# A change to a kernel

A Trainium2 kernel in raw Bass. Each change is traced through the code before it is run; then its result is given, and at the end why.

## The inputs

From the reference program:

~~~python
D_MODEL = 2048
BATCH = 1
SEQ = 256
DEPTH = 1
ALPHA = (2.0 * DEPTH) ** 0.25
BETA = (8.0 * DEPTH) ** -0.25
LN_EPS = 1e-5
RMS_EPS = 1e-5
SSD_D_INNER = 2 * D_MODEL
SSD_HEAD_DIM = 64
SSD_N_HEADS = SSD_D_INNER // SSD_HEAD_DIM
SSD_N_GROUPS = 8
SSD_HEADS_PER_GROUP = SSD_N_HEADS // SSD_N_GROUPS
SSD_D_STATE = 128
SSD_CONV_W = 4
SSD_CONV_DIM = SSD_D_INNER + 2 * SSD_N_GROUPS * SSD_D_STATE
SSD_CHUNK = 128
GLA_N_HEADS = 4
GLA_D_KEY = D_MODEL // 2
GLA_D_VALUE = D_MODEL
GLA_HEAD_K = GLA_D_KEY // GLA_N_HEADS
GLA_HEAD_V = GLA_D_VALUE // GLA_N_HEADS
GLA_GATE_RANK = 16
GLA_GATE_NORMALIZER = 16.0
GLA_CHUNK = 64
D_FF = 4 * D_MODEL
IN_SPLIT_SIZES = (SSD_D_INNER, SSD_CONV_DIM, SSD_N_HEADS, GLA_D_KEY, GLA_D_KEY, GLA_D_VALUE, GLA_D_VALUE, GLA_GATE_RANK, D_MODEL, D_MODEL)
D_IN_PROJ = SSD_D_INNER + SSD_CONV_DIM + SSD_N_HEADS + 2 * GLA_D_KEY + 2 * GLA_D_VALUE + GLA_GATE_RANK + 2 * D_MODEL
_first_inputs = first_inputs
DEPTH_2 = 2
GRID_W = 64
def setup_inputs(seed=0):
    out = dict(first_inputs(seed))
    for name, value in second_inputs(seed + 1).items():
        if name != "x":
            out[name + "_2"] = value
    return out
def setup_inputs(seed=0):
    import zlib
    import numpy as np
    out = dict(_drawn_inputs(seed))
    spreads = {}
    factors = {'norm_pre_2': 4.485,
     'norm_post_2': 6.879,
     'a_q_norm_2': 8.0,
     'a_k_norm_2': 8.0,
     'b_q_norm_2': 8.0,
     'b_kv_norm_2': 8.0,
     'c_rpb_2': 8.0}
    for name, (base, spread) in spreads.items():
        noise = np.random.default_rng([zlib.crc32(name.encode()), seed]).standard_normal(out[name].shape)
        drawn = base * np.exp(spread * noise) if base else spread * noise
        out[name] = __import__('jax').numpy.asarray(drawn.astype(out[name].dtype))
    for name, factor in factors.items():
        out[name] = (out[name] * factor).astype(out[name].dtype)
    return out
~~~

## The kernel

This version passes the check below. Parts that the changes do not touch are left out, as marked.

~~~python
from contextlib import ExitStack
import numpy as np
import concourse.bass as bass
import concourse.mybir as mybir
F32 = mybir.dt.float32
F32R = mybir.dt.float32r
ALU = mybir.AluOpType
ACT = mybir.ActivationFunctionType
AX = mybir.AxisListType.X
P = 128
S = 256
NT = S // P
# ... lines 13 to 43 left out
LAYERS = 2
HD = 128
A_H, A_KV, B_H, C_H = 8, 2, 4, 4
B_QL, B_KVL, B_ROPE = 512, 256, 64
GRID = 64
ROWS = S // GRID
# ... lines 50 to 62 left out
C2_K = C2_Q + C_H * HD
C2_V = C2_K + C_H * HD
C2_G = C2_V + C_H * HD
N_IN2 = C2_G + C_H * HD
DR = 2 * ROWS - 1
# ... lines 68 to 70 left out
HB = SSD_HG // 2
# ... lines 72 to 82 left out
class Tally:
# ... lines 84 to 92 left out
    def __getitem__(self, key):
        key = key if isinstance(key, tuple) else (key,)
        return self.sem, 1 if self.table is None else self.table[key]
# ... lines 96 to 103 left out
class Block:
    def __init__(self, number, first, weight, x0, kts, n, kind, info, every):
        self.number, self.first, self.weight, self.x0, self.kts, self.n = number, first, weight, x0, kts, n
        self.kind, self.info, self.every = kind, info, every
        self.half = number % 2
# ... lines 109 to 112 left out
        self.before, self.ends, self.flush = [], False, False
# ... lines 114 to 123 left out
def in_turn(blocks):
# ... lines 125 to 129 left out
    for b in blocks:
        for q in range(b.pieces):
# ... lines 132 to 135 left out
            if name is None:
# ... lines 137 to 141 left out
class Beside:
    def __init__(self, stages, sides):
        self.stages, self.coming, self.running = stages, list(sides), []
    def reach(self, p, every):
# ... lines 146 to 148 left out
        for one in list(self.running):
            while one[1] <= p:
# ... lines 151 to 154 left out
                one[1] = p + every if after is None else one[0] + after
# ... lines 156 to 164 left out
def rows(ap):
    return ap.rearrange("(t p) n -> p t n", p=P)
def row_of(w, n):
    return w.rearrange("(a n) -> a n", a=1).partition_broadcast(P)
def tokens(t):
    return slice(t * P, (t + 1) * P)
# ... lines 171 to 176 left out
def schedule(i):
    blocks, sides = [], []
    def block(weight, x0, kts, n, kind, *info, every=2):
        first = blocks[-1].last + 1 if blocks else 0
        blocks.append(Block(len(blocks), first, weight, x0, kts, n, kind, info, every))
        return blocks[-1]
    def beside(b, name, *info, at=None):
        sides.append((b.first + (b.every - 1 if at is None else at), name, info))
    def edge_of(n, last):
# ... lines 186 to 192 left out
        sides.append((b.last if b is last[-1] else last[-1].last, "edge", (n,)))
# ... lines 194 to 201 left out
    def into(col, every=1):
        return block(weight_at(w_in, col, BLK), 0, KT, BLK, "dram", "proj", col, every=every)
    w_dt, w_gk = weight_at(w_in, COL_DT, SSD_H), weight_at(w_in, COL_GK, GLA_R)
    block(lambda q: w_dt(q) + w_gk(q), 0, KT, SSD_H + GLA_R, "dram", "shared", 0).before = [("start",)]
# ... lines 206 to 222 left out
    beside(blocks[-1], "lower", at=0)
    upper = [KT + k if k < KT else k - KT for k in range(2 * KT)]
    for h in range(NB):
        b = block(weight_at(i["w_ssd_branch"][0], h * BLK, BLK), 0, 2 * KT, BLK, "ssd_branch", h, every=1)
# ... lines 227 to 250 left out
    for l in range(LAYERS):
        w_in2 = i["w_in_2"][l]
        def into2(col):
            return block(weight_at(w_in2, col, BLK), 0, KT, BLK, "dram", "proj2", col, l, every=1)
# ... lines 255 to 257 left out
        beside(b, "skew", l, at=10)
        block(weight_at(w_in2, C2_CQ, BLK), 0, KT, BLK, "latent_in", 0, l, every=1)
        def up_q(col, n):
            block(weight_at(i["b_w_uq_2"][l], col, n), KT + 8, B_QL // P, n, "dram", "latent", col, l, every=1)
        def up_kv(col):
            block(weight_at(i["b_w_ukv_2"][l], col, BLK), KT + 12, B_KVL // P, BLK, "dram", "latent",
# ... lines 264 to 289 left out
        edge_of(2 + l, blocks[-2:])
    blocks[-1].ends = True
    sides.sort(key=lambda one: one[0])
    return blocks, sides
def emit(nc, ctx, values, i, out):
    tallies = []
    def tally(name, step=1):
        tallies.append(Tally(nc, ctx, name, values, step))
        return tallies[-1]
# ... lines 299 to 304 left out
    def scratch(name, shape):
        return nc.dram_tensor(name, shape, F32, kind="Internal").ap()
# ... lines 307 to 311 left out
    drained = sb("stage", [P, 2, NT, BLK])
# ... lines 313 to 328 left out
    dram = {
        "proj": scratch("proj", [S, N_IN]),
        "shared": scratch("shared", [S, SSD_H + GLA_R]),
        "proj2": scratch("proj2", [S, N_IN2]),
        "latent": scratch("latent", [S, 2048]),
    }
    proj, proj2 = rows(dram["proj"]), rows(dram["proj2"])
    gated = rows(scratch("gated", [S, D]))
    heads_y = rows(scratch("heads_y", [S, SSD_IN]))
    heads_o = rows(scratch("heads_o", [S, D]))
    skew = scratch("skew", [C_H * DR, GRID, P])
    decays = scratch("decays", [NT * SSD_H, P])
    blocks, sides = schedule(i)
    places = [(b, q) for b in blocks for q in range(b.pieces)]
    landed = [tally(f"raw{n}_landed", 16) for n in range(RAW_RING)]
    split_hi = tally("split_hi")
    split_lo = tally("split_lo")
    summed = tally("summed")
    drain_act = tally("drain_act")
    drain_dve = tally("drain_dve")
    stored = [tally(f"stored{n}", 16) for n in range(2)]
# ... lines 350 to 355 stand in the diff
    out_done = tally("out_done", 16)
    start = stage("start")
    shared = stage("shared", "pe act dve pool")
    ssd = stage("ssd")
    turned = stage("turned")
    gla = stage("gla")
    merge = stage("merge")
    total_up = stage("total", "act dve")
    edge = stage("edge")
    tail = tally("tail")
    hidden = stage("hidden", "pe act dve")
    unit = stage("unit")
    post = stage("post", "act dve")
    def both_landed(b):
        return [stored[n][c.number] for n in range(2) for c in [last_store(b, n)] if c is not None]
    def last_store(b, half):
        done = [c for c in blocks[:b.number + 1] if c.half == half and c.kind in ("dram", "ssd_branch")]
        return done[-1] if done else None
    def store_before(b):
        return last_store(blocks[b.number - 1], b.half) if b.number else None
    def drained_by(b):
        return drain_dve[b.number] if b.own is None else edge.dve["sum", b.own, b.info[1], NT - 1]
    start_of = {}
    for b in blocks:
        start_of.setdefault((b.kind, *b.info), b)
    room = Room()
    xin = room(NT, D)
    room = Room()
    TAB = 10
# ... lines 385 to 436 left out
    junk = drained[:, :, :, :].rearrange("p a t n -> p (a t n)")
# ... lines 438 to 447 left out
    tok_of = lambda c: slice(c * GLA_C, (c + 1) * GLA_C)
    part_of = lambda c: slice((c % 2) * GLA_C, (c % 2 + 1) * GLA_C)
# ... lines 450 to 477 left out
    class Neighbour:
        def __init__(self):
            room = Room(work2)
            self.q, self.k, self.v, self.gate = room(NT, UW), room(NT, UW), room(NT, UW), room(NT, UW)
            self.qt, self.kt, self.pt = room(C_H, S), room(C_H, S), room(UNIT_H, S)
            self.bias, self.mask = room(NT, C_H * S), room(NT, S)
            self.probs = [four(self.q), four(self.k)]
    ga, la, lu, nu = Grouped(), Latents(), LatentUnit(), Neighbour()
    def tensor():
# ... lines 487 to 644 left out
        def latents(l):
            for n, at in ((1, 2), (0, 10)):
                x, _, w, tiles = la.parts[n]
                yield at
                for t in range(NT):
                    if n == 0:
                        pe.wait_ge(*unit.dve["latent_lo", l, 1, t])
                    pe.wait_ge(*unit.dve["latent", l, n, t])
                    turn(6 + t, x[:, t, :], tiles).then_inc(*unit.pe("latent", l, n, t))
        def turn_heads(key, source, banks, width, heads):
            for hh in range(heads):
                for t in range(NT):
                    op = pe.transpose(bank[banks[hh // 2]][0:width, (hh % 2) * S + t * P:(hh % 2) * S + (t + 1) * P],
                                      source(hh, t), ident[:, :])
            op.then_inc(*unit.pe(*key))
        def attend(key, at, parts, value, probs, pt, gate):
            yield at
            pe.wait_ge(*unit.act["kt", *key])
            for t in range(NT):
                for hh in range(UNIT_H):
                    o_ = bank[4 + 2 * t + hh // 2][:, (hh % 2) * S:(hh % 2 + 1) * S]
                    for n, (qf, kf) in enumerate(parts):
                        op = pe.matmul(o_, qf(hh)[:, tokens(t)], kf(hh), start=(n == 0), stop=(n == len(parts) - 1))
                op.then_inc(*unit.pe("scores", *key, t))
            def turn_probs(t):
                pe.wait_ge(*unit.act["exp", *key, t, 3])
                for hh in range(UNIT_H):
                    for kt in range(NT):
                        at = ((hh % 2) * NT + kt) * P
                        op = pe.transpose(bank[4 + hh // 2][:, at:at + P], probs[t][:, hh, kt * P:(kt + 1) * P],
                                          ident[:, :])
                op.then_inc(*unit.pe("turned_probs", *key, t))
            def times_values(t):
                pe.wait_ge(*unit.act["pt", *key, t])
                for hh in range(UNIT_H):
                    for kt in range(NT):
                        op = pe.matmul(bank[6 + t][:, hh * HD:(hh + 1) * HD], pt[:, hh, kt * P:(kt + 1) * P],
                                       value(hh, kt), start=(kt == 0), stop=(kt == NT - 1))
# ... lines 683 to 693 left out
            for t in range(NT):
                pe.wait_ge(*unit.dve["gated", *key, t])
                turn(6 + t, gate[:, t, :]).then_inc(*unit.pe("turned_out", *key, t))
# ... lines 697 to 719 left out
        def neighbour(l):
# ... lines 721 to 723 left out
            turn_heads(("q", *key), lambda h, t: nu.q[:, t, h * HD:(h + 1) * HD], (4, 5), HD, C_H)
            turn_heads(("k", *key), lambda h, t: nu.k[:, t, h * HD:(h + 1) * HD], (6, 7), HD, C_H)
            yield from attend(key, UNIT_STEP["scores"], [(lambda h: nu.qt[:, h, :], lambda h: nu.kt[:, h, :])],
                              lambda h, kt: nu.v[:, kt, h * HD:(h + 1) * HD], nu.probs, nu.pt, nu.gate)
        stages = {"start": at_start, "shared": ssd_shared, "ssd": ssd_group, "lower": turned_lower,
                  "gla_begin": gla_begin, "gla": gla_head, "heads_o": turn_heads_o, "sum_begins": nothing,
                  "edge": nothing, "skew": nothing, "latents": latents, "grouped": grouped,
                  "latent_unit": latent_unit, "neighbour": neighbour, "post_begins": nothing}
        def result(b):
            if b.kind == "gla_branch":
                j = b.info[0]
                for t in range(NT):
# ... lines 736 to 738 left out
                    turn(6 + t, merged[:, b.half, t, :]).then_inc(*merge.pe("turned", j, t))
            if b.kind == "hidden":
                f, j = b.info
                for t in range(NT):
                    if f or j:
                        pe.wait_ge(*hidden.dve["lo", *((f, j - 1) if j else (f - 1, NB - 1)), t])
                    pe.wait_ge(*drain_dve[b.number])
                    turn(6 + t, hid[:, b.half, t, :]).then_inc(*hidden.pe("turned", f, j, t))
        def factor_ready(b, q, ts):
# ... lines 748 to 751 left out
            if b.kind == "sum" and b.info[1] == 0 and q % 2 == 0:
# ... lines 753 to 757 left out
                if what[0] == "heads":
                    pe.wait_ge(*unit.dve["out_lo", what[1], *(("a", 0), ("a", 1), ("b", 0))[k], 1])
                if what[0] == "rest":
                    pe.wait_ge(*unit.dve["out_lo", what[1], "c", 0, 1])
            if b.kind == "ssd_branch" and b.info[0] == 0:
# ... lines 763 to 767 left out
            if b.kind == "gla_branch" and b.info[0] == 0 and q % 2 == 0:
                pe.wait_ge(*merge.dve["o_lo", 2 * k + 1])
            if b.kind == "dram" and b.info[0] == "latent" and b.info[1] in (0, 2 * BLK) and q == 0:
                pe.wait_ge(*unit.dve["latent_lo", b.info[2], 1 if b.info[1] else 0, 1])
        def stream():
            beside = Beside(stages, sides)
            for b, q, ts in in_turn(blocks):
# ... lines 775 to 779 left out
                if q == 0 and ts[0] == 0:
                    for name, *info in b.before:
                        for _ in stages[name](*info):
                            pass
                    if b.number >= 2:
                        pe.wait_ge(*drained_by(blocks[b.number - 2]))
# ... lines 786 to 788 left out
                for k in range(b.per):
                    xk = b.tile(q, k)
                    for t in ts:
                        a, z_ = q == 0 and k == 0, q == b.pieces - 1 and k == b.per - 1
                        o = bank[2 * b.half + t][:, 0:b.n]
# ... lines 794 to 801 left out
                if b.number and q == b.drain_at and not (blocks[b.number - 1].flush or blocks[b.number - 1].own is not None):
                    result(blocks[b.number - 1])
# ... lines 804 to 810 left out
    def scalar():
# ... lines 812 to 829 left out
        def log1p_exp(st, key, to, e, u):
# ... lines 831 to 833 left out
            A(to, u, ACT.Ln).then_inc(*st.act("ln", *key))
        def at_start():
            act.dma_start(ident[:, :], i["identity"]).then_inc(*load[0]("identity"))
            x = rows(i["x"][0])
# ... lines 838 to 844 left out
        def ssd_shared():
            yield 6
            act.wait_ge(*stored[0][0])
            act.dma_start(tri, i["causal"]).then_inc(*load[0]("tri"))
            act.dma_start(t_a, rows(dram["shared"])[:, :, 0:SSD_H]).then_inc(*load[0]("t_a"))
# ... lines 850 to 865 left out
            act.dma_start(decays, flat(t_b)).then_inc(*side_out("decays"))
        def ssd_group(g):
            if g == 0:
                all_stored(start_of["dram", "proj", COL_XBC])
                act.wait_ge(*side_out["decays"])
            else:
                all_stored(start_of["dram", "proj", COL_XBC + g * BLK])
                act.wait_ge(*ssd.pe["off", g - 1])
                act.wait_ge(*ssd.dve["squares", g - 1, 0])
            act.dma_start(uin[:, :, 0:CH], proj[:, :, COL_XBC + g * CH:COL_XBC + (g + 1) * CH]).then_inc(
                *load[0]("ssd", g))
            at = COL_BC + g * P
            act.dma_start(uin[:, :, CH:CH + P], proj[:, :, at:at + P]).then_inc(*load[0]("ssd", g))
            at += SSD_G * SSD_N
            act.dma_start(uin[:, :, CH + P:CH + 2 * P], proj[:, :, at:at + P]).then_inc(*load[0]("ssd", g))
            act.dma_start(flat(cw), i["conv"][g]).then_inc(*load[0]("ssd", g))
            act.dma_start(dec.rearrange("p t h n -> p t (h n)"),
                          bass.AP(decays.tensor, g * SSD_HG * P, [[0, P], [SSD_H * P, NT], [1, SSD_HG * P]])).then_inc(
                *load[2]("ssd", g))
            def conv(tiles):
                for c in tiles:
                    act.wait_ge(*ssd.dve["conv", g, CONV_W - 1, c])
                    A(cv[:, c, :], cv[:, c, :], ACT.Silu, bias=cw[:, c, CONV_W:CONV_W + 1]).then_inc(
# ... lines 889 to 904 left out
            for t, hb in DEC_PARTS:
                for h in range(hb * HB, (hb + 1) * HB):
                    op = A(dec[:, t, h, :], dec[:, t, h, :], ACT.Relu, bias=gt[:, CS + t, h:h + 1], scale=-1.0)
                op.then_inc(*ssd.act("lag", g, t, hb))
            for t, hb in DEC_PARTS:
                some = dec[:, t, hb * HB:(hb + 1) * HB, :]
                act.wait_ge(*ssd.act["lag", g, t, hb])
                A(some, some, ACT.Exp, scale=-1.0).then_inc(*ssd.act("dec", g, t, hb))
# ... lines 913 to 918 left out
            all_stored(start_of["dram", "proj", COL_Z + g * BLK])
            if g:
                act.wait_ge(*ssd.dve["out", g - 1])
            act.dma_start(z, proj[:, :, COL_Z + g * CH:COL_Z + (g + 1) * CH]).then_inc(*load[1]("ssd", g))
            act.dma_start(nw, row_of(i["ssd_norm_w"][0][g * CH:(g + 1) * CH], CH)).then_inc(*load[1]("ssd", g))
            yield SSD_STEP["x"]
            if g > SSD_UPPER:
                act.wait_ge(*side_out["heads_y", g - 1])
# ... lines 927 to 944 left out
            else:
                act.wait_ge(*ssd.dve["out", g])
                act.dma_start(heads_y[:, :, g * CH:(g + 1) * CH], xt).then_inc(*side_out("heads_y", g))
        def turned_lower():
# ... lines 949 to 951 left out
            act.wait_ge(*side_out["heads_y", SSD_G - 1])
# ... lines 953 to 955 left out
            all_stored(start_of["dram", "proj", COL_GATE])
            gate_of(s_gate, s_grow, 0, 0)
            end = start_of["ssd_branch", 0].first
# ... lines 959 to 969 left out
        def gla_begin():
            act.wait_ge(*ssd.dve["out", SSD_G - 1])
            act.wait_ge(*ssd.pe["off", SSD_G - 1])
            act.wait_ge(*side_out["heads_y", SSD_G - 1])
            act.dma_start(low, rows(dram["shared"])[:, :, SSD_H:SSD_H + GLA_R]).then_inc(*load[2]("low"))
            for to, name in ((tri64, "causal64"), (most, "most64"), (least, "least64")):
                act.dma_start(to, i[name]).then_inc(*load[2]("low"))
# ... lines 977 to 981 left out
        def gla_head(h):
# ... lines 983 to 985 left out
            all_stored(start_of["dram", "proj", COL_G])
            for to, at, n in ((g_q, COL_Q, GLA_K), (g_k, COL_K, GLA_K), (g_v, COL_V, GLA_V)):
                act.dma_start(to, proj[:, :, at + h * n:at + (h + 1) * n]).then_inc(*load[0]("gla", h))
# ... lines 989 to 996 left out
            all_stored(start_of["dram", "proj", COL_G + h * BLK])
            act.dma_start(g_g, proj[:, :, COL_G + h * GLA_V:COL_G + (h + 1) * GLA_V]).then_inc(*load[1]("gla", h))
# ... lines 999 to 1002 left out
            for c in (0, 2, 1):
                for kk in range(2):
                    at = slice(kk * S + c * GLA_C, kk * S + (c + 1) * GLA_C)
                    op = A(flat(e3)[:, at], bank[4][:, at], ACT.Exp, scale=-1.0, bias=last[:, kk, c:c + 1])
# ... lines 1007 to 1027 left out
            act.dma_start(heads_o[:, :, h * GLA_V:(h + 1) * GLA_V], g_o).then_inc(*side_out("heads_o", h))
        def turn_heads_o():
            act.wait_ge(*side_out["heads_o", GLA_H - 1])
# ... lines 1031 to 1035 left out
            begin = start_of["ssd_branch", NB - 1].first
# ... lines 1037 to 1043 left out
        def gate_of(gate, grow, j, which):
            at = COL_GATE + which * D + j * BLK
            act.dma_start(gate, proj[:, :, at:at + BLK]).then_inc(*mix_in[which](j))
# ... lines 1047 to 1052 left out
        def others(j):
            if j:
                act.wait_ge(*merge.dve["merged", j - 1, NT - 1])
            all_stored(start_of["ssd_branch", j])
            act.dma_start(other, gated[:, :, j * BLK:(j + 1) * BLK]).then_inc(*other_in(j))
            gate_of(m_gate, m_grow, j, 1)
        def sum_begins(n):
            if n == 0:
# ... lines 1061 to 1063 left out
                for t in range(NT):
                    act.dma_start(total[:, t, :], rows(i["x"][0])[:, t, :]).then_inc(*load[1]("total"))
# ... lines 1066 to 1076 left out
            if n == 0:
                act.wait_ge(*drain_dve[start_of["ssd_branch", NB - 1].number])
# ... lines 1079 to 1087 left out
        def edge_stage(n):
# ... lines 1089 to 1099 left out
            def send(t, chunk):
                act.wait_ge(*edge.dve["y", n, chunk])
                act.dma_start(rows(out[0])[:, t, :], total[:, t, :]).then_inc(*out_done(n - 1, t))
# ... lines 1103 to 1115 left out
            if n == 3:
                for m, (c, t) in enumerate(CHUNKS):
                    act.wait_ge(*edge.dve["y", n, m])
                    cols = slice(c * BLK, (c + 1) * BLK)
                    act.dma_start(rows(out[0])[:, t, cols], total[:, t, cols]).then_inc(*out_done(n - 1, m))
# ... lines 1121 to 1141 left out
        def make_skew(l):
            act.wait_ge(*edge.dve["zeros", l])
            for hh in range(C_H):
                act.dma_start(la.edge[hh * DR:(hh + 1) * DR, GRID - WIN_C:GRID - WIN_C + DC],
                              i["c_rpb_2"][l, hh, WIN_R - ROWS:WIN_R - ROWS + DR, :]).then_inc(*load[2]("edge", l))
            yield 4
            act.wait_ge(*load[2]["edge", l])
            act.dma_start(skew, wide(la.edge[0:C_H * DR, :].unsqueeze(1), [C_H * DR, GRID, P])).then_inc(
                *side_out("skew", l))
        def latents(l):
            act.dma_start(la.gq, row_of(i["b_q_norm_2"][l], B_QL)).then_inc(*load[0]("latents", l))
            act.dma_start(la.gkv, row_of(i["b_kv_norm_2"][l], B_KVL)).then_inc(*load[0]("latents", l))
            for n, at in ((1, 0), (0, 8)):
                x, _, w, tiles = la.parts[n]
                yield at
                act.wait_ge(*drain_act[start_of["latent_in", n, l].number])
                act.wait_ge(*drain_dve[start_of["latent_in", n, l].number])
# ... lines 1159 to 1164 left out
                for t in range(NT):
                    root_of(unit, (l, "latent", n, t), la.sq[:, 2 * n + t, :])
                yield at + 2
                for t in range(NT):
                    act.wait_ge(*unit.pe["latent", l, n, t])
                    high(6 + t, KT + 8 + 4 * n, t, tiles).then_inc(*unit.act("latent_hi", l, n, t))
        def out_of_banks(key, to, banks, width):
            heads = to.shape[1]
            act.wait_ge(*unit.pe[key])
            for h in range(0, heads, 2):
                n = min(2, heads - h)
                A(to[0:width, h:h + n, :], bank[banks[h // 2]][0:width, 0:n * S].rearrange("p (h n) -> p h n", h=n),
                  ACT.Copy).then_inc(*unit.act(*((key[0] + "t",) if key[0] in "qk" else (key[0],)), *key[1:]))
        def attend(key, at, probs, pt, scale, of_bias, gate, gate_col, x0):
            yield at
            def exponentials(t):
                act.wait_ge(*unit.dve["max", *key, t])
                for hh in range(UNIT_H):
                    src = (probs[t][:, hh, :] if of_bias
                           else bank[4 + 2 * t + hh // 2][:, (hh % 2) * S:(hh % 2 + 1) * S])
                    A(probs[t][:, hh, :], src, ACT.Exp, bias=small[:, t, hh:hh + 1], scale=1.0 if of_bias else scale,
                      accum_out=small[:, 2 + t, hh:hh + 1]).then_inc(*unit.act("exp", *key, t, hh))
# ... lines 1187 to 1204 left out
            for t in range(NT):
                act.wait_ge(*unit.pe["turned_out", *key, t])
                high(6 + t, x0, t).then_inc(*unit.act("out_hi", *key, t))
        def fetch_gate(key, gate, col):
            all_stored(start_of["dram", "proj2", col // BLK * BLK if col < C2_CQ else col, key[0]])
            act.dma_start(gate, proj2[:, :, col:col + UW]).then_inc(*gate_in(*key))
        def grouped(l, u):
            key = (l, "a", u)
            if u:
                act.wait_ge(*unit.pe["turned_out", l, "a", u - 1, NT - 1])
                act.wait_ge(*unit.dve["out_lo", l, "a", u - 1, NT - 1])
            else:
                act.wait_ge(*unit.pe["latent", l, 0, NT - 1])
                act.wait_ge(*unit.dve["latent_lo", l, 0, NT - 1])
                act.wait_ge(*side_out["skew", l])
            at = C2_AQ + u * UW
            all_stored(start_of["dram", "proj2", C2_AK, l])
            all_stored(start_of["dram", "proj2", at, l])
            act.dma_start(ga.q, proj2[:, :, at:at + UW]).then_inc(*load[0]("unit", *key))
            for to, at in ((ga.k, C2_AK), (ga.v, C2_AV)):
                act.dma_start(to, proj2[:, :, at + u * HD:at + (u + 1) * HD]).then_inc(*load[0]("unit", *key))
            act.dma_start(ga.gq, row_of(i["a_q_norm_2"][l], HD)).then_inc(*load[0]("unit", *key))
            act.dma_start(ga.gk, row_of(i["a_k_norm_2"][l], HD)).then_inc(*load[0]("unit", *key))
            act.dma_start(ga.cos, rows(i["cos128"])).then_inc(*load[0]("unit", *key))
            act.dma_start(ga.sin, rows(i["sin128"])).then_inc(*load[0]("unit", *key))
# ... lines 1230 to 1237 left out
        def latent_unit(l):
            key = (l, "b", 0)
            act.wait_ge(*unit.pe["turned_out", l, "a", 1, NT - 1])
            act.wait_ge(*unit.dve["out_lo", l, "a", 1, NT - 1])
            lat = rows(dram["latent"])
            for n in range(4):
                all_stored(start_of["dram", "latent", n * BLK, l])
            act.dma_start(lu.q, lat[:, :, 0:B_H * QW]).then_inc(*load[0]("unit", *key))
            act.dma_start(lu.kv, lat[:, :, 2 * BLK:4 * BLK]).then_inc(*load[0]("unit", *key))
            act.dma_start(lu.cos, rows(i["cos64"])).then_inc(*load[0]("unit", *key))
            act.dma_start(lu.sin, rows(i["sin64"])).then_inc(*load[0]("unit", *key))
            yield UNIT_STEP["turn2"]
            out_of_banks(("q", *key), lu.qt, (4, 5), HD)
            out_of_banks(("kpe", *key), lu.kpe, (6,), B_ROPE)
            yield UNIT_STEP["turn"]
            out_of_banks(("qpe", *key), lu.qpe, (4, 5), B_ROPE)
            out_of_banks(("k", *key), lu.kt, (6, 7), HD)
            yield from attend(key, UNIT_STEP["scores"], lu.probs, lu.pt, QW ** -0.5, False, lu.gate, C2_BG, KT + A_H)
        def neighbour(l):
            key = (l, "c", 0)
            act.wait_ge(*unit.pe["turned_out", l, "b", 0, NT - 1])
            act.wait_ge(*unit.dve["out_lo", l, "b", 0, NT - 1])
# ... lines 1260 to 1273 stand in the diff
            yield from attend(key, UNIT_STEP["scores"], nu.probs, nu.pt, HD ** -0.5, True, nu.gate, C2_G,
                              KT + A_H + B_H)
        def post_begins(l):
            act.wait_ge(*unit.pe["turned_out", l, "c", 0, NT - 1])
            act.wait_ge(*unit.dve["out_lo", l, "c", 0, NT - 1])
            act.wait_ge(*out_done[l, NT - 1])
            act.dma_start(post_g, row_of(i["norm_post_2"][l], D)).then_inc(*load[1]("post", l))
            if l + 1 < LAYERS:
                act.dma_start(pre_gs[l + 1], row_of(i["norm_pre_2"][l + 1], D)).then_inc(*load[2]("pre", l + 1))
            act.dma_start(xr, rows(out[0])).then_inc(*load[0]("xr", l))
            all_stored(start_of["sum", ("rest", l), 0, True])
            yield
        stages = {"start": at_start, "shared": ssd_shared, "ssd": ssd_group, "lower": turned_lower,
                  "gla_begin": gla_begin, "gla": gla_head, "heads_o": turn_heads_o, "sum_begins": sum_begins,
                  "edge": edge_stage, "skew": make_skew, "latents": latents, "grouped": grouped,
                  "latent_unit": latent_unit, "neighbour": neighbour, "post_begins": post_begins}
        def scaled(b):
            if b.kind == "latent_in" or b.info[0] == "proj2":
                act.wait_ge(*edge.act["root", 1 + b.info[-1], "hs"])
                return {"scale": hs[:, 0, :]}
            return {}
        def result(b):
            before = store_before(b)
            if b.kind == "dram":
                act.wait_ge(*summed[b.last])
                if before:
                    act.wait_ge(*stored[b.half][before.number])
                A(drained[:, b.half, 0, 0:b.n], bank[2 * b.half][:, 0:b.n], ACT.Copy, **scaled(b)).then_inc(
                    *drain_act(b.number))
            if b.kind == "latent_in":
                n, l = b.info
                act.wait_ge(*summed[b.last])
                x, _, w, _ = la.parts[n]
                if n:
                    A(kr[:, 0, :], bank[2 * b.half][:, w:b.n], ACT.Copy, **scaled(b))
                A(x[:, 0, :], bank[2 * b.half][:, 0:w], ACT.Copy, **scaled(b)).then_inc(*drain_act(b.number))
            if b.kind == "ssd_branch":
                h = b.info[0]
                sigmoid(s_gate, 0, h)
            if b.kind == "gla_branch":
                j = b.info[0]
                sigmoid(m_gate, 1, j)
# ... lines 1316 to 1322 left out
            if b.kind == "hidden":
                f, j = b.info
                if j == 0:
                    act.wait_ge(*summed[start_of["hidden", f, 0].first - 1])
                for t in range(NT):
                    act.wait_ge(*hidden.pe["turned", f, j, t])
                    high(6 + t, KT + 4 * j, t).then_inc(*hidden.act("hi", f, j, t))
            if b.kind == "sum":
                what, j, _ = b.info
                if what[0] == "rest":
                    act.wait_ge(*drain_dve[b.number])
                    for t in range(NT):
                        if j or t:
                            act.wait_ge(*post.act.now)
# ... lines 1337 to 1347 stand in the diff
                act.dma_start(gated[:, :, h * BLK:(h + 1) * BLK], drained[:, b.half, :, :]).then_inc(
                    *stored[b.half](b.number))
                if h + 1 < NB:
                    gate_of(s_gate, s_grow, h + 1, 0)
        def stream():
            beside = Beside(stages, sides)
            early = 0
            for b in blocks:
                for name, *info in b.before:
                    for _ in stages[name](*info):
                        pass
                while early < AHEAD:
                    convert(early)
                    early += 1
                for q in range(b.pieces):
                    p = b.first + q
                    if p + AHEAD < len(places):
                        convert(p + AHEAD)
                    if b.number and q == b.drain_at and not (blocks[b.number - 1].flush or blocks[b.number - 1].own is not None):
                        result(blocks[b.number - 1])
                    if b.number and q == b.store_at and not (blocks[b.number - 1].flush or blocks[b.number - 1].own is not None):
                        store(blocks[b.number - 1])
                    beside.reach(p, b.every)
                if b.ends:
                    beside.finish()
                if b.flush:
                    result(b)
                    store(b)
        stream()
        act.wait_ge(*out_done.now)
        for t in stored + [side_out]:
            act.wait_ge(*t.now)
    def vector():
        dve = nc.vector
        TT, STT, TS = dve.tensor_tensor, dve.scalar_tensor_tensor, dve.tensor_scalar
        def convert(p):
            b, q = places[p]
            dve.wait_ge(*split_hi[p])
            TT(w_lo[:, p % SPLIT_RING, 0:b.per, 0:b.n], raw[:, p % RAW_RING, 0:b.per, 0:b.n],
               w_hi[:, p % SPLIT_RING, 0:b.per, 0:b.n].bitcast(F32), ALU.subtract).then_inc(*split_lo(p))
        def lower(b, x0, t, n=4):
            full = bank[b][:, 0:n * P].rearrange("p (k n) -> p k n", k=n)
            return TT(x_lo[:, x0:x0 + n, tokens(t)], full, x_hi[:, x0:x0 + n, tokens(t)].bitcast(F32), ALU.subtract)
        def root_of(st, key, to, sums, n, eps):
            TS(to, sums, 1.0 / n, eps, ALU.mult, ALU.add).then_inc(*st.dve("mean", *key))
            dve.wait_ge(*st.dve.now)
            dve.reciprocal(to, to).then_inc(*st.dve("recip", *key))
        def log1p_exp(st, key, to, x, e, u):
# ... lines 1396 to 1406 left out
            TT(to, to, e, ALU.subtract).then_inc(*st.dve("log", *key))
# ... lines 1408 to 1434 left out
        def ssd_group(g):
# ... lines 1436 to 1466 left out
            for t, hb in DEC_PARTS:
                some = dec[:, t, hb * HB:(hb + 1) * HB, :]
                dve.wait_ge(*ssd.act["dec", g, t, hb])
                TT(some, some, wide(cbm[:, t, :].unsqueeze(1), [P, HB, P]), ALU.mult).then_inc(
# ... lines 1471 to 1528 left out
        def gla_begin():
            dve.wait_ge(*ssd.dve["out", SSD_G - 1])
            dve.wait_ge(*ssd.pe["off", SSD_G - 1])
            dve.wait_ge(*side_out["heads_y", SSD_G - 1])
# ... lines 1533 to 1538 left out
        def gla_head(h):
# ... lines 1540 to 1573 left out
            for n, (c, to) in enumerate(((0, g_kd[:, :, 0:GLA_C]), (2, g_kd[:, :, GLA_C:P]), (1, g_k2[:, :, GLA_C:P]))):
                dve.wait_ge(*gla.act["left", h, n])
                TT(to, k[:, :, tok_of(c)], by_kk(flat(e3))[:, :, tok_of(c)], ALU.mult).then_inc(
# ... lines 1577 to 1586 left out
            for half in range(2):
                part = part_of(half)
                inner = att[part, 0:NT, part]
                TT(inner, bank[4][part, 0:NT * P].rearrange("p (t n) -> p t n", t=NT)[:, :, part],
                   wide(most[part, :].unsqueeze(1), [GLA_C, NT, GLA_C]), ALU.min).then_inc(*gla.dve("most", h, half))
# ... lines 1592 to 1599 left out
            if h:
                dve.wait_ge(*side_out["heads_o", h - 1])
# ... lines 1602 to 1619 left out
        def edge_stage(n):
            ends = [b for b in blocks if b.own == n]
            def sums(t):
                for b in ends:
                    what, j, _ = b.info
                    dve.wait_ge(*(summed[b.last] if t else tail[b.number]))
                    dve.wait_ge(*drain_dve.now)
                    some = total[:, t, j * BLK:(j + 1) * BLK]
                    TT(some, bank[2 * b.half + t][:, :], some, ALU.add).then_inc(*edge.dve("sum", n, j, t))
                dve.wait_ge(*edge.dve.now)
                if n < 2:
                    dve.bn_stats(stats[:, t, 6 * (NB - 1):], some).then_inc(*edge.dve("stats", n, t))
# ... lines 1632 to 1644 left out
            def chunk(m):
                c, t = CHUNKS[m]
                cols = slice(c * BLK, (c + 1) * BLK)
                some = total[:, t, cols]
                if n < 2:
                    STT(some, some, mean_var[:, t, 0:1], ln_g[:, cols], ALU.subtract, ALU.mult).then_inc(
                        *edge.dve("centred", n, m))
                    dve.wait_ge(*edge.dve.now)
                    op = STT(some, some, mean_var[:, t, 1:2], ln_b[:, cols], ALU.mult, ALU.add)
                else:
                    dve.wait_ge(*load[0]["xr", n - 2])
                    op = STT(some, some, root[:, t, :], xr[:, t, cols], ALU.mult, ALU.add)
                op.then_inc(*edge.dve("chunk" if n == 0 else "y", n, m))
                if n in (1, 2):
# ... lines 1659 to 1662 left out
                    TT(hns[n - 1][:, m % HN_RING, :], some, pre_gs[n - 1][:, cols], ALU.mult).then_inc(
# ... lines 1664 to 1709 left out
        def latents(l):
            for n, at in ((1, 0), (0, 8)):
# ... lines 1712 to 1714 left out
                for t in range(NT):
                    s = la.sq[:, 2 * n + t, :]
                    dve.wait_ge(*unit.act["latent_sq", l, n, t])
                    root_of(unit, (l, "latent", n, t), s, s, w, 1e-6)
                for t in range(NT):
                    dve.wait_ge(*unit.act["root", l, "latent", n, t])
                    STT(x[:, t, :], x[:, t, :], la.sq[:, 2 * n + t, :], g, ALU.mult, ALU.mult).then_inc(
                        *unit.dve("latent", l, n, t))
# ... lines 1723 to 1726 left out
        def rope(x, heads, n, cos, sin, tmp, done):
# ... lines 1728 to 1730 left out
            for s in range(2):
                for hh in range(heads):
                    op = TT(ts[:, hh, :, s, :], xs[:, hh, :, 1 - s, :], ss[:, :, s, :], ALU.mult)
# ... lines 1734 to 1749 left out
        def attend(key, at, probs, scale, bias, gate, x0):
            yield at
            factor = 1.0 if bias is not None else scale
            def maxima(t):
                top = small[:, t, 0:4]
                dve.wait_ge(*unit.pe["scores", *key, NT - 1 if bias is not None else t])
                for n in range(2):
                    sc = bank[4 + 2 * t + n][:, :].rearrange("p (h n) -> p h n", h=2)
                    if bias is not None:
                        pb = probs[t][:, 2 * n:2 * n + 2, :]
                        STT(pb, sc, scale, bias[:, t, 2 * n:2 * n + 2, :], ALU.mult, ALU.add).then_inc(
# ... lines 1761 to 1789 left out
            for t in range(NT):
                dve.wait_ge(*unit.act["out_hi", *key, t])
                lower(6 + t, x0, t).then_inc(*unit.dve("out_lo", *key, t))
# ... lines 1793 to 1813 left out
            key = (l, "b", 0)
            yield UNIT_STEP["norm"]
            dve.wait_ge(*load[0]["unit", *key])
            for t in range(NT):
                if t:
                    dve.wait_ge(*unit.dve.now)
                heads = lu.q[:, t, :].rearrange("p (h n) -> p h n", n=QW)[:, :, HD:QW]
                rope(heads, B_H, B_ROPE, lu.cos[:, t, :], lu.sin[:, t, :], lu.tmp, ("q" if t else "q0", *key))
                dve.wait_ge(*unit.dve.now)
                rope(kr[:, t:t + 1, :], 1, B_ROPE, lu.cos[:, t, :], lu.sin[:, t, :], lu.tmp[:, 0:1, :],
                     ("k" if t else "k0", *key))
            yield from attend(key, UNIT_STEP["scores"], lu.probs, QW ** -0.5, None, lu.gate, KT + A_H)
# ... lines 1826 to 1832 stand in the diff
                    *unit.dve("mask", *key, t))
            dve.wait_ge(*unit.dve.now)
            yield from attend(key, UNIT_STEP["scores"], nu.probs, HD ** -0.5,
                              nu.bias.rearrange("p t (h n) -> p t h n", h=C_H), nu.gate, KT + A_H + B_H)
        def times_gain(l, j, ts=tuple(range(NT))):
            dve.wait_ge(*load[1]["post", l])
            for t in ts:
                dve.wait_ge(*post.act["square", l, j, t])
                some = total[:, t, j * BLK:(j + 1) * BLK]
                TT(some, some, post_g[:, j * BLK:(j + 1) * BLK], ALU.mult).then_inc(*post.dve("gain", l, j, t))
        def nothing(*_):
            yield
        stages = {"start": at_start, "shared": ssd_shared, "ssd": ssd_group, "lower": turned_lower,
                  "gla_begin": gla_begin, "gla": gla_head, "heads_o": turn_heads_o, "sum_begins": nothing,
                  "edge": edge_stage, "skew": make_skew, "latents": latents, "grouped": grouped,
                  "latent_unit": latent_unit, "neighbour": neighbour, "post_begins": nothing}
        def out_of_bank(b, to, sums):
            if b.kind == "latent_in" or b.info[0] == "proj2":
                dve.wait_ge(*edge.act["root", 1 + b.info[-1], "hs"])
                return TS(to, sums, hs[:, 1, :], None, ALU.mult)
            return dve.tensor_copy(to, sums)
        def result(b):
            before = store_before(b)
            dve.wait_ge(*summed[b.last])
            if b.kind == "dram":
                if before:
                    dve.wait_ge(*stored[b.half][before.number])
                dve.wait_ge(*drain_act[b.number])
                out_of_bank(b, drained[:, b.half, 1, 0:b.n], bank[2 * b.half + 1][:, 0:b.n]).then_inc(
                    *drain_dve(b.number))
            if b.kind == "latent_in":
                n, l = b.info
                x, _, w, _ = la.parts[n]
                if n:
                    out_of_bank(b, kr[:, 1, :], bank[2 * b.half + 1][:, w:b.n])
                dve.wait_ge(*drain_act[b.number])
                out_of_bank(b, x[:, 1, :], bank[2 * b.half + 1][:, 0:w]).then_inc(*drain_dve(b.number))
            if b.kind == "ssd_branch":
                h = b.info[0]
                sigmoid(s_gate, s_grow, 0, h)
                if before:
                    dve.wait_ge(*stored[b.half][before.number])
                dve.wait_ge(*merge.act["gate", 0, h, NT - 1])
                for t in range(NT):
                    op = TT(drained[:, b.half, t, :], bank[2 * b.half + t][:, :], s_gate[:, t, :], ALU.mult)
                op.then_inc(*drain_dve(b.number))
            if b.kind == "gla_branch":
                j = b.info[0]
                sigmoid(m_gate, m_grow, 1, j)
                if j >= 2:
                    dve.wait_ge(*merge.pe["turned", j - 2, NT - 1])
                dve.wait_ge(*merge.act["gate", 1, j, NT - 1])
                for t in range(NT):
                    op = TT(merged[:, b.half, t, :], bank[2 * b.half + t][:, :], m_gate[:, t, :], ALU.mult)
                op.then_inc(*drain_dve(b.number))
                dve.wait_ge(*drain_dve.now)
                dve.wait_ge(*other_in[j])
                for t in range(NT):
                    TT(merged[:, b.half, t, :], merged[:, b.half, t, :], other[:, t, :], ALU.add).then_inc(
# ... lines 1892 to 1895 left out
            if b.kind == "hidden":
# ... lines 1897 to 1899 left out
                for t in range(NT):
                    sums = bank[2 * b.half + t][:, :]
                    TS(hid[:, b.half, t, :], sums, 0.0, None, ALU.max).then_inc(*hidden.dve("relu", f, j, t))
                    dve.wait_ge(*hidden.dve.now)
                    op = TT(hid[:, b.half, t, :], hid[:, b.half, t, :], sums, ALU.mult)
                op.then_inc(*drain_dve(b.number))
# ... lines 1906 to 1908 left out
            if b.kind == "sum":
# ... lines 1910 to 1916 left out
                if what[0] == "rest" and j == 0:
                    dve.wait_ge(*drain_dve.now)
                if what[0] == "down" and what[1]:
                    dve.wait_ge(*drain_dve.now)
                for t in range(NT):
                    to = total[:, t, j * BLK:(j + 1) * BLK]
                    sums = bank[2 * b.half + t][:, :]
                    op = TT(to, sums, to, ALU.add) if add else dve.tensor_copy(to, sums)
                op.then_inc(*drain_dve(b.number))
                if what in (("mix",), ("down", FF // D - 1)):
                    dve.wait_ge(*drain_dve.now)
# ... lines 1928 to 1932 left out
        def stream():
            beside = Beside(stages, sides)
            early = 0
            for b in blocks:
                for name, *info in b.before:
# ... lines 1938 to 1942 left out
                for q in range(b.pieces):
                    p = b.first + q
                    if p + AHEAD < len(places):
                        convert(p + AHEAD)
                    if b.number and q == b.drain_at and not (blocks[b.number - 1].flush or blocks[b.number - 1].own is not None):
                        result(blocks[b.number - 1])
                    beside.reach(p, b.every)
                if b.ends:
                    beside.finish()
                if b.flush:
                    result(b)
        stream()
    def gpsimd():
# ... lines 1956 to 1961 stand in the diff
            slot = p % RAW_RING
            if p >= RAW_RING:
                sp.wait_ge(*split_lo[p - RAW_RING])
            col = 0
            for part in b.weight(b.order[q]):
                width = part.shape[-1]
                sp.dma_start(raw[:, slot, 0:b.per, col:col + width], part).then_inc(*landed[slot](p))
                col += width
    sync()
    tensor()
    scalar()
# ... lines 1973 to 1975 left out
def constants():
# ... lines 1977 to 1981 left out
    for n, name in ((HD, "128"), (B_ROPE, "64")):
        half = n // 2
        freq = (np.float32(1.0) / (np.float32(10000.0) ** (np.arange(0, half, 2, dtype=np.float32)
                                                           / np.float32(half)))).astype(np.float32)
        parts_c, parts_s = [], []
        for pos in (tok // GRID, tok % GRID):
# ... lines 1988 to 1991 left out
    col = tok % GRID
    first = np.clip(col - WIN_C // 2, 0, GRID - WIN_C)[:, None]
    c["window"] = np.where((col[None, :] >= first) & (col[None, :] < first + WIN_C), 0.0, MASKED)
# ... lines 1995 to 2002 left out
def build(shapes, out_shape):
    def one(nc, values):
        i = {n: nc.dram_tensor(f"in_{n}", s, F32, kind="ExternalInput").ap() for n, s in shapes.items()}
        out = nc.dram_tensor("out", out_shape, F32, kind="ExternalOutput").ap()
# ... lines 2007 to 2022 left out
~~~

## The check

Each version is built for the chip and then run in the instruction-level simulator with its race detector on. The run must end, and the outputs must be finite and agree with the reference within bounds. A version can fail by a data race, a semaphore race, a deadlock, NaN or inf, wrong values, a read of memory that it has not written, or a refusal by the build. The simulator fills memory that was never written with NaN and refuses most reads of bytes that still belong to an earlier tile.

## Change 1, to the kernel above

~~~diff
--- before.py
+++ after.py
@@ -350,6 +350,7 @@
     load = [tally(f"load{n}", 16) for n in range(4)]
     half_in = [tally(f"half{n}_in", 16) for n in range(2)]
     gate_in = tally("gate_in", 16)
+    bias_in = tally("bias_in", 16)
     mix_in = [tally(f"mix{n}_in", 16) for n in range(2)]
     other_in = tally("other_in", 16)
     side_out = tally("side_out", 16)
@@ -1260,14 +1261,6 @@
             for to, at in ((nu.q, C2_Q), (nu.k, C2_K), (nu.v, C2_V)):
                 all_stored(start_of["dram", "proj2", at, l])
                 act.dma_start(to, proj2[:, :, at:at + UW]).then_inc(*load[0]("unit", *key))
-            act.dma_start(nu.mask, rows(i["window"])).then_inc(*load[1]("unit", *key))
-            for r in range(ROWS):
-                half = slice((r % 2) * GRID, (r % 2 + 1) * GRID)
-                for hh in range(C_H):
-                    act.dma_start(nu.bias[half, r // 2, hh * S:(hh + 1) * S].rearrange("p (a b) -> p a b", a=ROWS),
-                                  bass.AP(skew.tensor, (hh * DR + ROWS - 1 - r) * GRID * P + GRID - 1,
-                                          [[P - 1, GRID], [GRID * P, ROWS], [1, GRID]])).then_inc(
-                        *load[1]("unit", *key))
             yield UNIT_STEP["turn2"]
             out_of_banks(("q", *key), nu.qt, (4, 5), HD)
             out_of_banks(("k", *key), nu.kt, (6, 7), HD)
@@ -1337,11 +1330,6 @@
                         A(junk[:, t * BLK:(t + 1) * BLK], total[:, t, j * BLK:(j + 1) * BLK], ACT.Square,
                           accum_out=sq2[:, t, j:j + 1]).then_inc(*post.act("square", what[1], j, t))
         def store(b):
-            if b.kind == "dram":
-                act.wait_ge(*drain_act[b.number])
-                act.wait_ge(*drain_dve[b.number])
-                to = rows(dram[b.info[0]])[:, :, b.info[1]:b.info[1] + b.n]
-                act.dma_start(to, drained[:, b.half, :, 0:b.n]).then_inc(*stored[b.half](b.number))
             if b.kind == "ssd_branch":
                 h = b.info[0]
                 act.wait_ge(*drain_dve[b.number])
@@ -1826,7 +1814,7 @@
         def neighbour(l):
             key = (l, "c", 0)
             yield UNIT_STEP["scores"] - 1
-            dve.wait_ge(*load[1]["unit", *key])
+            dve.wait_ge(*bias_in[key[0]])
             for t in range(NT):
                 bt = nu.bias[:, t, :].rearrange("p (h n) -> p h n", h=C_H)
                 TT(bt, bt, wide(nu.mask[:, t, :].unsqueeze(1), [P, C_H, S]), ALU.add).then_inc(
@@ -1956,6 +1944,28 @@
         pool = nc.gpsimd
         pool.wait_ge(*start.pe["turned", 7])
         pool.memset(ones, 1.0).then_inc(*shared.pool("ones"))
+        def sends(some):
+            for b in some:
+                pool.wait_ge(*drain_act[b.number])
+                pool.wait_ge(*drain_dve[b.number])
+                to = rows(dram[b.info[0]])[:, :, b.info[1]:b.info[1] + b.n]
+                pool.dma_start(to, drained[:, b.half, :, 0:b.n]).then_inc(*stored[b.half](b.number))
+        def biases(l):
+            pool.wait_ge(*unit.pe["turned_out", l, "b", 0, NT - 1])
+            pool.wait_ge(*unit.dve["out_lo", l, "b", 0, NT - 1])
+            pool.wait_ge(*side_out["skew", l])
+            pool.dma_start(nu.mask, rows(i["window"])).then_inc(*bias_in(l))
+            for r in range(ROWS):
+                half = slice((r % 2) * GRID, (r % 2 + 1) * GRID)
+                for hh in range(C_H):
+                    pool.dma_start(nu.bias[half, r // 2, hh * S:(hh + 1) * S].rearrange("p (a b) -> p a b", a=ROWS),
+                                   bass.AP(skew.tensor, (hh * DR + ROWS - 1 - r) * GRID * P + GRID - 1,
+                                           [[P - 1, GRID], [GRID * P, ROWS], [1, GRID]])).then_inc(*bias_in(l))
+        sent = [b for b in blocks if b.kind == "dram"]
+        sends([b for b in sent if b.info[0] in ("shared", "proj")])
+        for l in range(LAYERS):
+            sends([b for b in sent if b.info[0] in ("proj2", "latent") and b.info[-1] == l])
+            biases(l)
     def sync():
         sp = nc.sync
         for p, (b, q) in enumerate(places):
~~~

### Trace

1. The diff by hunk.
 - Hunk 1 adds one tally, `bias_in`, step 16.
 - Hunk 2 removes the act-queue load of `nu.mask` and 16 loads of `nu.bias`, which counted on `load[1]("unit", *key)`.
 - Hunk 3 removes the `dram` arm of act's `store(b)`: waits on `drain_act` and `drain_dve`, a DMA from `drained[:, b.half]`, and increments of `stored[b.half](b.number)`.
 - Hunk 4 moves the vector `neighbour` wait from `load[1]` to `bias_in[l]`.
 - Hunk 5 makes gpsimd issue the `dram` stores on `stored[...]` and the bias loads on `bias_in`.

2. `bias_in` count. Per layer there is one mask DMA plus ROWS × C_H = 4 × 4 = 16 bias DMAs, so 17 × 16 = 272; layer 0 ends at 272 and layer 1 at 544. All come from gpsimd under key `l`, and the vector wait uses `key[0]`, which is `l`. Several increments under one key also occur in the passing code (`load[0]("unit", *key)` with seven DMAs in `grouped`), so a key stands for its last increment. The wait for 272 is met only when all 17 have landed: layer 1's loads need `unit.pe["turned_out", 1, "b", 0, 1]`, far later. Closed.

3. Are `nu.mask` and `nu.bias` free when Pool writes them? They overlay `work2`, used by the previous unit. `biases` waits `unit.pe["turned_out", l, "b", 0, NT - 1]` and `unit.dve["out_lo", l, "b", 0, NT - 1]`, the same two waits that head act's `neighbour`. Vector's last `out_lo` follows act's `out_hi`, so the latent unit's chain is behind it. Closed by those two lines.

4. Is `skew` written before Pool reads it? `pool.wait_ge(*side_out["skew", l])` is new and names the DMA in `make_skew`. Layer 1's rewrite of `skew` lies behind `edge.dve["zeros", 1]`, on the vector queue after `neighbour(0)`'s wait on `bias_in[0]`, unless the left-out lines place it oddly. The Trainium skill's DMA page says a dependent DMA must wait for the first one's full completion count; both directions have a semaphore. No fault is printed here.

5. Operands. Pool DMAs touch only SBUF and DRAM, with F32 on both sides, so there is no cast and no PSUM. The 4-D store pattern and the 3-D bias pattern are unchanged. The Trainium skill places plain DMAs on the GpSimd queue as legal.

6. Data order of the moved store. `sends` waits `drain_act[b.number]` and `drain_dve[b.number]` before reading `drained[:, b.half, :, 0:b.n]`, as the removed lines did. The next writer of that half waits `stored[b.half][before.number]`. The bytes are guarded provided that the values of `stored` mean what they did.

7. What does `stored[n]` mean now? Before, every increment came from the scalar body: `dram` and `ssd_branch` arms sat in one `store(b)`, walked in block order. Now `ssd_branch` still increments there:
 `act.dma_start(gated[...], drained[...]).then_inc(*stored[b.half](b.number))`
 while the `dram` blocks increment in the gpsimd body. Other printed tallies take increments from one engine body; `stage` keeps one per engine (`.pe`, `.act`, `.dve`, `.pool`).

8. How does a key become a number? `__getitem__` returns `self.sem, 1 if self.table is None else self.table[key]`, and `build` defines `one(nc, values)`. So a wait's number comes from a table of keys, with 1 as a placeholder when there is none. The `__call__` lines are left out. The use of `.now` in the middle of emission (`dve.wait_ge(*drain_dve.now)`, `act.wait_ge(*t.now)`) shows that a tally keeps a running count while instructions are emitted. A key's number is then the running count at its call, in the order in which Python emits the calls. Nothing printed sorts by block.

9. Emission order. The tail is `sync()`, `tensor()`, `scalar()`, then three lines left out, which can hold `vector()` and `gpsimd()`. With gpsimd emitted after scalar, the four `ssd_branch` blocks (h = 0..3, D 2048 in columns of BLK) are counted first. They are consecutive, so two fall on each half: on `stored[0]` they take 16 and 32, and on `stored[1]` likewise. The `dram` blocks follow: block 0 ("shared") has `stored[0][0]` = 48, block 2 has 64; on the other half block 1 has 48, block 3 has 64.

10. First trips with these numbers.
 - Block 0: `before` is None, so act and vector drain it. Pool sends it, and `stored[0]` becomes 16.
 - Block 1: no previous store on its half holds its drain. Once Pool sends it, `stored[1]` becomes 16.
 - Block 2, half 0: `store_before` gives block 0, so act runs `act.wait_ge(*stored[b.half][before.number])`, that is `stored[0] >= 48`. The semaphore holds 16.
 What could raise it? Block 2's own store needs `drain_act[2]`, behind this wait. Block 4 is later still. An `ssd_branch` store is issued by act itself, much later. Nothing can. Act's `ssd_shared` also has `act.wait_ge(*stored[0][0])`, the same unreachable 48, and may stop there first.

11. Would the other emission order rescue it? Suppose that gpsimd were emitted before scalar. Then `shared`, `proj`, `proj2` and `latent` are numbered first, and `ssd_branch` last. The early `proj` stores now match. But the `ssd_branch` stores run between `proj` and `proj2`; `others(j)` runs `all_stored(start_of["ssd_branch", j])`, whose number includes all the `proj2` and `latent` stores of both layers. Those blocks depend on the merge result, through `total` and the edge stage, so act waits for work that lies behind itself. Again a stop.

12. Do two queues race on `stored[n]`? In time, each half's next drain waits for the earlier store, so two stores on one half would not overlap under correct numbers. The numbering stops the run before later stores exist.

13. Remaining places. Could Pool block itself, with `sends` for layer l before `biases(l)`? Every `proj2` and `latent` block of the layer must drain before the biases; the schedule lines that place the last of them are left out, so this stays open. The final `act.wait_ge(*t.now)` on `stored` covers only scalar's increments if scalar is emitted first.

14. Weighing. The bias move and the store's data waits hold. The deciding fault is `stored`, split over two engine bodies while its numbers appear to follow emission order. Block 2's drain then asks for 48 with 16 available, on every schedule; the reverse emission order also stops, later. The counter's `__call__` is unseen, which leaves some chance that numbers are formed otherwise. The forecast is a hang.

Verdict before the run: it deadlocks (chance of passing: 16 in 100).

### Result

The version deadlocked.

~~~text
DeadlockException: Deadlock detected!
simulate(): machine quiescent with 48 timeline(s) still parked — deadlock:
  core 0 I-100: parked on SemWait { wait: SyncWait { sync_type: semaphore, id: 105, ant_name: Some("split_lo"), wait_mode: sem_ge_imm, wait_value: Some(20), wait_reg: None }, receive_overhead_ns: 0 }
  core 0 I-16810: parked on SemWait { wait: SyncWait { sync_type: semaphore, id: 109, ant_name: Some("stored0"), wait_mode: sem_ge_imm, wait_value: Some(48), wait_reg: None }, receive_overhead_ns: 4 }
  core 0 I-21750: parked on SemWait { wait: SyncWait { sync_type: semaphore, id: 104, ant_name: Some("split_hi"), wait_mode: sem_ge_imm, wait_value: Some(20), wait_reg: None }, receive_overhead_ns: 7 }
[cut]
~~~

## Trying a fix

Steps 7 to 10 found this fault: the two bodies split `stored`, and the message's parked wait on `stored0` for 48 is their 16 + 16 from the `ssd_branch` blocks plus block 0's 16. A repair needs one issuer in block order; Pool takes the `ssd_branch` stores, and the final waits use keys.

~~~diff
--- before.py
+++ after.py
@@ -1334,6 +1334,4 @@
                 h = b.info[0]
                 act.wait_ge(*drain_dve[b.number])
-                act.dma_start(gated[:, :, h * BLK:(h + 1) * BLK], drained[:, b.half, :, :]).then_inc(
-                    *stored[b.half](b.number))
                 if h + 1 < NB:
                     gate_of(s_gate, s_grow, h + 1, 0)
@@ -1364,6 +1362,6 @@
         stream()
         act.wait_ge(*out_done.now)
-        for t in stored + [side_out]:
-            act.wait_ge(*t.now)
+        for landing in both_landed(blocks[-1]) + [side_out.now]:
+            act.wait_ge(*landing)
     def vector():
         dve = nc.vector
@@ -1947,7 +1945,10 @@
         def sends(some):
             for b in some:
-                pool.wait_ge(*drain_act[b.number])
                 pool.wait_ge(*drain_dve[b.number])
-                to = rows(dram[b.info[0]])[:, :, b.info[1]:b.info[1] + b.n]
+                if b.kind == "dram":
+                    pool.wait_ge(*drain_act[b.number])
+                    to = rows(dram[b.info[0]])[:, :, b.info[1]:b.info[1] + b.n]
+                else:
+                    to = gated[:, :, b.info[0] * BLK:(b.info[0] + 1) * BLK]
                 pool.dma_start(to, drained[:, b.half, :, 0:b.n]).then_inc(*stored[b.half](b.number))
         def biases(l):
@@ -1962,6 +1963,6 @@
                                    bass.AP(skew.tensor, (hh * DR + ROWS - 1 - r) * GRID * P + GRID - 1,
                                            [[P - 1, GRID], [GRID * P, ROWS], [1, GRID]])).then_inc(*bias_in(l))
-        sent = [b for b in blocks if b.kind == "dram"]
-        sends([b for b in sent if b.info[0] in ("shared", "proj")])
+        sent = [b for b in blocks if b.kind in ("dram", "ssd_branch")]
+        sends([b for b in sent if b.info[0] not in ("proj2", "latent")])
         for l in range(LAYERS):
             sends([b for b in sent if b.info[0] in ("proj2", "latent") and b.info[-1] == l])
~~~

All printed increments of `stored` now come from Pool in block order, so block 0 is 16 on its half and each later number follows the stores before it. Each drain waits for the previous store of its half, which also orders the increments. The open risk is Pool's own order: a `proj2` block drained only after vector's wait on `bias_in` would stop the run, and the lines that place those blocks are left out. Chance of passing: 77 in 100.

The patched version passed the check.

The run confirms that one issuer in block order ends the deadlock in the simulator; the patched version was not run on a chip. The patch cures the fault and keeps the change, but gives up the `gated` stores on act's queue. "A repair needs one issuer in block order" is too strict: a counter of its own for each issuing body, with every wait naming the right one, would also make the numbers match. "the final waits use keys" is false for two of them: `out_done.now` and `side_out.now` stay. No run tested that hunk alone. The forecast's open risk did not come true.

## Why change 1 failed

A key's number is fixed by the order in which the engine bodies are emitted, while the semaphore rises in the order in which the stores run. The counting lines are left out, but the message bears this rule out. Before the change, one act queue issued both kinds of store in block order, so the two orders agreed.

A chip would hang too (not run): the Trainium skill's hang page lists unsatisfiable semaphore waits as a cause.

The trace in hindsight. The forecast was right. Steps 8 to 10 decided it. Step 8 inferred the running count, and step 9 the emission order and the split of two per half, from left-out lines; the printed wait value on `stored0` fits all three on half 0, while half 1's numbers are not printed.

Step 5 is false in "The 4-D store pattern": the integer `b.half` drops an axis from `drained`, leaving three, P by NT by n, on both sides.

Step 11's other emission order was not run. Step 13's doubt about Pool blocking itself is settled for the simulator by the patched version, which keeps each layer's `sends` before its `biases(l)` and passes. Step 13 also saw that the final wait through `.now` covers only what is counted by then; the patched version names the last store of each half there instead.

To carry over. When some of the increments of a shared counting semaphore move to another engine's queue, recompute the value behind each key from the order in which the builder emits the bodies, and compare it with the order in which the stores really run.
